# A change to a kernel

A Trainium2 kernel in raw Bass. Each change is traced through the code before it is run; then its result is given, and at the end why.

## The inputs

From the reference program:

~~~python
D_MODEL = 1024
BATCH = 1
SEQ = 1024
DEPTH = 1
PLE_DIM = 256
BLOCK = 128
EPS = 1e-6
ROPE_THETA = 10000.0
RET_HEADS = 4
RET_DK = 128
RET_DV = 128
RET_QKW = RET_HEADS * RET_DK
RET_VW = RET_HEADS * RET_DV
SGU_GROUPS = 4
SGU_GROUP_CH = 128
SGU_WIDTH = SGU_GROUPS * SGU_GROUP_CH
ATT_HEADS = 8
ATT_KV_HEADS = 2
ATT_DH = 64
ATT_GROUP = ATT_HEADS // ATT_KV_HEADS
ATT_QW = ATT_HEADS * ATT_DH
ATT_KVW = ATT_KV_HEADS * ATT_DH
WINDOW = 128
NEG_INF = -1e30
PEER_HEADS = 8
PEER_KEYS = 128
PEER_EXPERTS = PEER_KEYS * PEER_KEYS
PEER_QDIM = 256
PEER_TOPK = 16
IN_WIDTHS = (RET_QKW, RET_QKW, RET_VW, RET_VW,
             SGU_WIDTH, SGU_WIDTH,
             ATT_QW, ATT_KVW, ATT_KVW,
             D_MODEL, D_MODEL, D_MODEL)
D_IN = sum(IN_WIDTHS)
kernel_name = 'hybrid_retention_sgu_swa_peer_encoder'
_drawn_inputs = setup_inputs
def setup_inputs(seed: int = 0) -> dict:
    key = jax.random.key(seed)
    ks = jax.random.split(key, 26)
    nrm = lambda k, shp, sc: jax.random.normal(k, shp, jnp.float32) * sc
    gain = lambda k, shp: 1.0 + 0.05 * jax.random.normal(k, shp, jnp.float32)
    base_decay = jnp.log(2.0 ** (5.0 + jnp.arange(RET_HEADS, dtype=jnp.float32)) - 1.0)
    return {
        'x': nrm(ks[0], (BATCH, SEQ, D_MODEL), 1.0),
        'p': nrm(ks[1], (DEPTH, BATCH, SEQ, PLE_DIM), 1.0),
        'norm_mix': gain(ks[2], (DEPTH, D_MODEL)),
        'w_in': nrm(ks[3], (DEPTH, D_MODEL, D_IN), D_MODEL ** -0.5),
        'ret_decay': base_decay[None, None, :] + nrm(ks[4], (DEPTH, 2, RET_HEADS), 0.1),
        'ret_norm': gain(ks[5], (DEPTH, RET_VW)),
        'sgu_ln_g': gain(ks[6], (DEPTH, SGU_WIDTH)),
        'sgu_ln_b': nrm(ks[7], (DEPTH, SGU_WIDTH), 0.05),
        'sgu_w': nrm(ks[8], (DEPTH, SGU_GROUPS, BLOCK, BLOCK), BLOCK ** -0.5),
        'sgu_b': 1.0 + nrm(ks[9], (DEPTH, SGU_GROUPS, BLOCK), 0.1),
        'att_q_norm': gain(ks[10], (DEPTH, ATT_DH)),
        'att_k_norm': gain(ks[11], (DEPTH, ATT_DH)),
        'att_sink': nrm(ks[12], (DEPTH, ATT_HEADS), 0.5),
        'w_proj_ret': nrm(ks[13], (DEPTH, RET_VW, D_MODEL), RET_VW ** -0.5),
        'w_proj_sgu': nrm(ks[14], (DEPTH, SGU_WIDTH, D_MODEL), SGU_WIDTH ** -0.5),
        'w_proj_att': nrm(ks[15], (DEPTH, ATT_QW, D_MODEL), ATT_QW ** -0.5),
        'w_out': nrm(ks[16], (DEPTH, D_MODEL, D_MODEL), D_MODEL ** -0.5),
        'norm_ffn': gain(ks[17], (DEPTH, D_MODEL)),
        'peer_wq': nrm(ks[18], (DEPTH, D_MODEL, PEER_HEADS * PEER_QDIM), D_MODEL ** -0.5),
        'peer_keys': nrm(ks[19], (DEPTH, PEER_HEADS, 2, PEER_KEYS, PEER_QDIM // 2), (PEER_QDIM // 2) ** -0.5),
        'peer_u': nrm(ks[20], (DEPTH, PEER_EXPERTS, D_MODEL), D_MODEL ** -0.5),
        'peer_v': nrm(ks[21], (DEPTH, PEER_EXPERTS, D_MODEL), PEER_HEADS ** -0.5),
        'norm_ple': gain(ks[22], (DEPTH, D_MODEL)),
        'ple_gate': nrm(ks[23], (DEPTH, D_MODEL, D_MODEL), D_MODEL ** -0.5),
        'ple_proj': nrm(ks[24], (DEPTH, PLE_DIM, D_MODEL), PLE_DIM ** -0.5),
    }
def setup_inputs(seed=0):
    import zlib
    import numpy as np
    out = dict(_drawn_inputs(seed))
    spreads = {}
    factors = {'att_q_norm': 6.827, 'att_k_norm': 6.717, 'att_sink': 8.0, 'norm_ple': 6.931}
    for name, (base, spread) in spreads.items():
        noise = np.random.default_rng([zlib.crc32(name.encode()), seed]).standard_normal(out[name].shape)
        drawn = base * np.exp(spread * noise) if base else spread * noise
        out[name] = __import__('jax').numpy.asarray(drawn.astype(out[name].dtype))
    for name, factor in factors.items():
        out[name] = (out[name] * factor).astype(out[name].dtype)
    return out
~~~

## The kernel

This version passes the check below. Parts that the changes do not touch are left out, as marked.

~~~python
from contextlib import ExitStack
import numpy as np
import concourse.bass as bass
from concourse import mybir
from concourse.alu_op_type import AluOpType as ALU
F32 = mybir.dt.float32
BF16 = mybir.dt.bfloat16
U32 = mybir.dt.uint32
ACT = mybir.ActivationFunctionType
AX = mybir.AxisListType
P = 128
S, D = 1024, 1024
T = S // P
DC = D // P
assert DC == T
EPS = 1e-6
RH, RD = 4, 128
RW = RH * RD
G, GC = 4, 128
AH, AKV, AD = 8, 2, 64
AW, AKW = AH * AD, AKV * AD
WIN = 3 * P
NEG = -1e30
PH, PK, PC, TOPK = 8, 128, 128, 16
NSEL = PH * TOPK
CAND = TOPK * TOPK
PLE = 256
HB = 512
KEPT = 3
# ... lines 30 to 36 stand in the diff
    def new(self, nc, name):
        self.taken.append((name, nc.alloc_semaphore(name)))
        return self.taken[-1][1]
    def prime(self, nc):
        for name, semaphore in self.taken:
            if not name.rstrip("0123456789").endswith(("_in", "_step")):
                nc.gpsimd.sem_inc(semaphore, FIRST)
        nc.all_engine_barrier()
    def clear(self, nc):
        nc.clear_and_free_semaphores([semaphore for _, semaphore in self.taken])
        nc.all_engine_barrier()
        self.taken = []
class Order:
    def __init__(self, eng, sem):
        self.eng, self.sem, self.n = eng, sem, 0
    def __call__(self, ins):
        ins.then_inc(self.sem, 1)
        self.n += 1
        self.eng.wait_ge(self.sem, self.n)
    def hold(self):
        self.eng.sem_inc(self.sem, 1)
        self.n += 1
    def turn(self):
        self.hold()
        self.eng.sem_clear(self.sem)
        self.n = 0
def ring(eng, ins, sem, value):
    ins.then_inc(sem, 1)
    eng.wait_ge(sem, value + FIRST)
def wide(ap, n):
    return ap.unsqueeze(2).to_broadcast([ap.shape[0], ap.shape[1], n])
def over(ap, n):
    return ap.unsqueeze(1).to_broadcast([ap.shape[0], n, ap.shape[1]])
def matmuls(pe, out, pairs):
    for n, (lhsT, rhs) in enumerate(pairs):
        last = pe.matmul(out, lhsT, rhs, start=(n == 0), stop=(n == len(pairs) - 1))
# ... lines 73 to 139 left out
        pb = lambda n, s: ctx.enter_context(nc.psum_tensor("k_" + n, s, F32))
# ... lines 141 to 333 left out
def branches_stage(nc, A, R, X):
    Q_A, Q_R, G_R = (n * HB for n in range(KEPT))
    with ExitStack() as ctx:
        sem = lambda n: R["semaphores"].new(nc, "b_" + n)
        sb = lambda n, s: ctx.enter_context(nc.sbuf_tensor("b_" + n, s, F32))
        pb = lambda n: ctx.enter_context(nc.psum_tensor("b_" + n, [P, HB], F32))
# ... lines 340 to 402 left out
        def _(pe):
# ... lines 404 to 437 left out
            def tile(t, before):
# ... lines 439 to 482 left out
                for out, done, left, right in ((p5, "inner_done", st, lambda hs: v[:, hs]), (p6, "cross_b_done", qt, lambda hs: R["state_b"][:, t + 1, hs]),
                                               (p7, "cross_f_done", qt, lambda hs: R["state_f"][:, t, hs])):
                    if out is p6:
                        pe.wait_ge(Z["states_ready"], 1 + FIRST)
                    if out is p7:
# ... lines 488 to 608 left out
                to(dve.tensor_reduce(small[:, 16:20], hv(tb[:]), AX.X, ALU.add), "ss_ready")
                masked(t, (4, 5))
                masked(t, (6, 7))
                step(dve.tensor_reduce(att[:, 0:AH], sc[:], AX.X, ALU.max))
                step(tt(att[:, 0:AH], att[:, 0:AH], R["sink"][:], ALU.max))
                step(tt(att[:, 3 * AH:4 * AH], R["sink"][:], att[:, 0:AH], ALU.subtract))
                to(dve.tensor_scalar(att[:, AH:2 * AH], att[:, 0:AH], -1.0, None, ALU.mult), "max_ready")
                dve.wait_ge(Z["rms_ready"], t + 1 + FIRST)
                step(dve.reciprocal(small[:, 20:24], small[:, 20:24]))
                dve.wait_ge(Z["silu_ready"], t + 1 + FIRST)
                step(tt(hv(tb[:]), hv(silu[:]), wide(small[:, 20:24], RD), ALU.mult))
                to(tt(ta[:], ta[:], tb[:], ALU.mult), "yr_ready")
            sb_ = lambda n: hv(R["state_b"][:, n, :])
            step(dve.memset(R["state_b"][:, T, :], 0.0))
            for t in range(T - 2, -1, -1):
                step(tt(hv(ta[:]), sb_(t + 2), wide(R["decays"][:, 32 + RH:32 + 2 * RH], RD), ALU.mult))
                last = tt(sb_(t + 1), sb_(t + 1), hv(ta[:]), ALU.add)
                if t:
                    step(last)
            ring(dve, last, Z["states_ready"], 1)
            dve.wait_ge(gain_in, 16)
            tiles(dve, tile)
            keep_retained(T - 1)
            keep_probs(T - 1, range(AH))
            attended(T - 1)
GROUPS = ((0, 1), (2, 3, 4), (5, 6, 7))
PAIRS = T * NSEL // 2
HEAD_PAIRS = TOPK // 2
RING = 4
CHUNK = 2048
UNITS = 6
DIAGS = 3
TENSOR_ROWS = 2 * ((1, 3, 5, 7),) + 3 * ((1, 3, 5, 6, 7),) + 3 * ((1, 2, 3, 5, 6, 7),)
ACCS = 3
SPARE = len(GROUPS[0])
PLE_TILES = ((0, 1), (2, 3, 4, 5, 6, 7))
# ... lines 645 to 651 stand in the diff
        self.n_pa, self.n_pb, self.chunk, self.n_chunks = n_pa, n_pb, chunk, n_chunks
        self.pa, self.pb = (), ()
        self.g, self.i, self.n, self.half, self.j, self.y, self.t = g, i, n, half, j, y, t
class Plan:
    def __init__(self):
        self.jobs, self.chunks, self.last_job = [], [], {}
        self.n_y = 0
        self.of = {}
        self.group(0)
        self.group(1)
        self.ple(PLE_TILES[0])
        self.group(2)
        self.ple(PLE_TILES[1])
        self.place()
        self.count()
        self.searches()
    def add(self, key, kind, us, pa=0, pb=0, chunk=None, n_chunks=0, **at):
        job = Job(kind, us, key, pa, pb, chunk, n_chunks, **at)
        self.jobs.append(job)
        self.of[(kind, *key)] = job
        return job
    def count(self):
        self.jobs.sort(key=lambda job: job.slot)
        self.at = [[] for _ in range(self.n_slots)]
        n_pa = n_pb = 0
        for job in self.jobs:
            job.pa, n_pa = tuple(range(n_pa, n_pa + job.n_pa)), n_pa + job.n_pa
            job.pb, n_pb = tuple(range(n_pb, n_pb + job.n_pb)), n_pb + job.n_pb
            for k in range(job.n_chunks):
                self.last_job[job.chunk + k] = job
            self.at[job.slot].append(job)
        self.tails, self.heads = ([[] for _ in range(self.n_slots)] for _ in range(2))
        for job in self.jobs:
            if job.head is not None and job.head < job.slot:
                self.tails[job.slot].append(job)
# ... lines 687 to 689 left out
    def take(self, source, *indices):
        first = len(self.chunks)
        self.chunks += [(source, n) for n in indices]
        return first
    def group(self, g):
        tiles = GROUPS[g]
        k = len(tiles)
        for kind, first in (("vs", 0), ("us", 2)):
            c = self.take("w_late", first, first + 1)
# ... lines 699 to 715 left out
        for half in range(2):
# ... lines 717 to 762 left out
    def place(self):
        slot, used = 0, 0.0
        jobs = iter([job for job in self.jobs if job.t is None])
        for job in jobs:
# ... lines 767 to 774 left out
        for key, after in OPENING:
            self.of[key].slot = slot + after
        self.first = slot + 6
        rest = [job for job in jobs if job.slot is None]
        us, at = 0.0, float(self.first)
        of_group = [sum(job.us for job in rest if job.g == g) for g in range(len(GROUPS))]
        rate = [PROLOGUE_US] + [0.0] * (len(GROUPS) - 1)
        begin = self.first + of_group[0] / PROLOGUE_US
        for g in range(1, len(GROUPS)):
            end = self.first + GROUPS[g][0] * NSEL // 2 - 2 * HEAD_PAIRS - 8
            rate[g] = of_group[g] / (end - begin)
            begin = self.first + len(PLE_TILES[0]) * NSEL // 2 + 8
        for job in rest:
            if job.g == 2:
                at = max(at, float(begin))
            at = max(at, float(self.earliest(job)))
            if job.n_chunks == 2:
                job.head = int(at)
                at += job.us / 2 / rate[job.g]
                job.slot = int(at)
                at += job.us / 2 / rate[job.g]
            else:
                job.slot = int(at)
                at += job.us / rate[job.g]
        self.end = self.first + PAIRS
        self.n_slots = self.end + 12
        self.place_ple()
    def ple(self, tiles):
        c = self.take("w_late", 34, 35, 36, 37)
        for t in tiles:
            self.add((t,), "hturn", 1.8, pb=2, t=t)
            for half in range(2):
                self.add((t, half), "pproj", 1.8, pb=1, t=t, half=half)
            for half in range(2):
                self.add((t, half), "pgate", 6.9, pa=1, chunk=c + 2 * half, n_chunks=2, t=t, half=half)
    def place_ple(self):
        free = 0
        for t in range(T):
            queries = [job.slot for job in self.jobs if job.kind == "query" and job.g <= (t not in PLE_TILES[0]) + 1]
# ... lines 814 to 820 stand in the diff
    def searches(self):
        self.order = [(t, h) for t in range(T) for h in range(PH)]
        self.parts, self.part_slot = [[] for _ in range(self.n_slots)], {}
        ready = lambda q: self.of["scored", self.order[q][0], self.order[q][1] // 2].slot + 1
        def put(slot, q, part):
            assert slot >= ready(q), (slot, q, ready(q))
            self.parts[slot].append((q, part))
            self.part_slot[q, part] = slot
        for q in range(2):
            for part, after in enumerate((-2, -2, -2, -1)):
                put(self.first + after + q, q, part)
        for q in range(2, T * PH):
            for part, after in enumerate((3, 4, 5, 7)):
                put(self.first + (q - 2) * HEAD_PAIRS + after, q, part)
def late_stage(nc, A, R, X):
    plan = Plan()
    with ExitStack() as ctx:
        sem = lambda n: R["semaphores"].new(nc, "l_" + n)
        sb = lambda n, s, d=F32: ctx.enter_context(nc.sbuf_tensor("l_" + n, s, d))
        psum = lambda n, s: ctx.enter_context(nc.psum_tensor("l_" + n, s, F32))
        K, K0 = max(len(g) for g in GROUPS), len(GROUPS[0])
        rows = sb("rows", [P, SLOTS, 2 * D])
        ring_rest = sb("ring", [P, RING - 2, CHUNK])
        xt = R["xt"]
        yt = sb("yt", [P, 2 * K * RW])
        merged = sb("merged", [P, K, D])
        ht, o = sb("ht", [P, D]), sb("o", [P, D])
        xn, acc = sb("xn", [P, 2, D]), sb("acc", [P, ACCS, D])
        sgk = sb("sgk", [P, 2 * PH * PK])
        gain = sb("gain", [P, D])
        p_t = sb("p_t", [P, 2, 2, P])
        diag = [sb(f"diag{n}", [P, P]) for n in range(DIAGS)]
        s_in = sb("s_in", [P, 2, 2, PK])
        hot = sb("hot", [P, TOPK, 2, TOPK])
        top, top_at, top_f = sb("top", [P, 2, TOPK]), sb("top_at", [P, 2, TOPK], U32), sb("top_f", [P, 2, TOPK])
        best, best_at = sb("best", [P, 2, TOPK]), sb("best_at", [P, TOPK], U32)
# ... lines 857 to 865 left out
        pb = [psum(f"pb{n}", [P, HB]) for n in range(4)]
# ... lines 867 to 880 left out
        wide_chunk = lambda first, c: chunk(first + c // 4).rearrange("p (c n) -> p c n", c=4)[:, c % 4, :]
# ... lines 882 to 885 left out
        turned = lambda g, i: (ht, o, gain)[i][:] if GROUPS[g] is last else xt[:, i, :]
# ... lines 887 to 900 left out
        row_in = [sem(f"row{n}_in") for n in range(SLOTS)]
# ... lines 902 to 919 left out
        def freed_pb(eng, n):
            eng.wait_ge(pb_free[n % 4], n // 4 + 1)
        def loaded(eng, n):
            wait(eng, ring_in[n % RING], (n // RING + (n % RING >= 2)) * 16)
        def pair_of(s):
            g = s - plan.first
            return g if 0 <= g < PAIRS else None
        @block.sync
        def _(sp):
# ... lines 929 to 954 left out
            def load_mixing(g):
                if g == 1:
                    sp.wait_ge(pb_done, plan.of["score", 0, 4 * len(GROUPS[0]) - 1].pb[0] + 1)
                if g == 2:
                    sp.wait_ge(pb_done, plan.of["pproj", PLE_TILES[0][-1], 1].pb[0] + 1)
# ... lines 960 to 978 left out
            def load_xn(t):
# ... lines 980 to 982 left out
                wait(sp, dot_done, (t - 1) * NSEL)
# ... lines 984 to 994 left out
            def load_p(t):
                if t > 1:
                    sp.wait_ge(pb_done, plan.of["pproj", t - 2, 1].pb[0] + 1)
# ... lines 998 to 1003 left out
                load_chunk(n)
            load_mixing(0)
            sp.dma_start(b_mix[:], A["sgu_b_col"]).then_inc(b_mix_in, 16)
            load_group(0)
            sp.dma_start(gain[:], A["norm_ffn"].partition_broadcast(P)).then_inc(gain_in, 16)
            chunks_at, scores_at, normed_at = ([[] for _ in range(plan.n_slots)] for _ in range(3))
            for g, group in enumerate(GROUPS):
                for i in range(len(group) if 0 < g < len(GROUPS) - 1 else 0):
                    normed_at[plan.of["out", g, 1, i].slot + 3].append((g, i))
            for n in range(RING, len(plan.chunks)):
                chunks_at[plan.last_job[n - RING].slot].append(n)
            for q, (t, h) in list(enumerate(plan.order))[2:]:
                scores_at[max(plan.part_slot[q - 2, 2] if q > 1 else 0, plan.of["scored", t, h // 2].slot)].append(q)
            for s in range(plan.n_slots):
                for g in range(len(GROUPS)):
                    if s == plan.of["proj", g, 1, len(GROUPS[g]) - 1].slot:
                        load_branch(g, 2)
                    if s == plan.of["turn", g, len(GROUPS[g]) - 1].slot:
                        load_x(g)
                        load_keys(g)
                    if g and s == plan.of["score", g - 1, 4 * len(GROUPS[g - 1]) - 1].slot:
                        load_group(g)
                    if g and s == (plan.of["score", 0, 4 * len(GROUPS[0]) - 1] if g == 1 else plan.of["pproj", PLE_TILES[0][-1], 1]).slot + 1:
                        load_mixing(g)
                for g, i in normed_at[s]:
                    store_normed(g, i)
                for q in scores_at[s]:
                    load_scores(q)
                for t in range(K0, last[0]):
                    g = [n for n, group in enumerate(GROUPS) if t in group][0]
                    stored = plan.of["out", g, 1, GROUPS[g].index(t)].slot + 5
                    if s == max(stored, plan.first - 1 if t < 2 else plan.first + (t - 1) * NSEL // 2 + 1):
                        load_xn(t)
                    given = plan.of["pgate", t - ACCS, 1].slot + 4 if t >= ACCS else 0
                    if s == max(stored, plan.first - 1 if t < 2 else plan.first + (t - 1) * NSEL // 2 + 9, given):
                        load_h(t)
# ... lines 1040 to 1046 stand in the diff
                            store_half(t, half)
                for n in range(len(PLE_TILES)):
                    if s == plan.of["score", n + 1, 4 * len(GROUPS[n + 1]) - 1].slot + 1:
                        load_wp(n)
            for n in range(ACCS):
                sp.wait_ge(out_done[n], len(range(n, T, ACCS)) * 32)
        @block.gpsimd
        def _(pool):
            def row(r):
                c, n = divmod(r, TOPK)
                if n == 0:
                    pool.wait_ge(chosen, c + 1)
                    pool.tensor_copy(at[:, c % 2, :], expert[:, c % 3, :]).then_inc(at_ready, 1)
                    pool.wait_ge(at_ready, c + 1)
                if r >= SLOTS:
                    if on_tensor(r - SLOTS):
                        pool.wait_ge(acc2_done, n_pe(r - SLOTS) + 1)
                    else:
                        pool.wait_ge(acc_done, n_dve(r - SLOTS) + 1)
                pool.indirect_dma_start(out=rows[:, r % SLOTS, :], out_offset=None, in_=A["peer_uv"],
                                        in_offset=bass.IndirectOffsetOnAxis(ap=at[:, c % 2, n:n + 1], axis=0)).then_inc(row_in[r % SLOTS], 16)
            for r in range(T * NSEL):
                row(r)
            for k in range(SLOTS):
                pool.wait_ge(row_in[k], len(range(k, T * NSEL, SLOTS)) * 16)
        @block.tensor
        def _(pe):
            def into_pa(n):
                wait(pe, pa_free[n % 2], n // 2)
                return pa[n % 2]
            def into_pb(n):
                wait(pe, pb_free[n % 4], n // 4)
                return pb[n % 4]
            def turn8(job, x_c):
                for half in range(2):
                    out = into_pb(job.pb[half])
# ... lines 1083 to 1120 left out
            def proj(job):
# ... lines 1122 to 1124 left out
                if br == 1:
                    freed_pb(pe, plan.of["yst", job.g, job.i].pb[0])
# ... lines 1127 to 1132 left out
            def out(job, whole):
                for n in plan.of["turn", job.g, job.i].pb:
                    freed_pb(pe, n)
                last = head(job, into_pb(job.pb[0])[:], mt(job.i), whole)
                if whole:
                    last.then_inc(pb_done, 1)
            def out_rest(job):
                tail(job, pb[job.pb[0] % 4][:], mt(job.i)).then_inc(pb_done, 1)
            def turn_normed(job):
                pe.wait_ge(xs_ready, sum(len(group) for group in GROUPS[:job.g]) + job.i + 1)
                turn8(job, lambda c: scaled(job.g, job.i)[:, c * P:(c + 1) * P])
            def query(job, whole):
                for n in plan.of["xt", job.g, job.i].pb:
                    freed_pb(pe, n)
                last = head(job, into_pa(job.pa[0])[:], turned(job.g, job.i), whole)
                if whole:
                    last.then_inc(pa_done, 1)
            def query_rest(job):
                tail(job, pa[job.pa[0] % 2][:], turned(job.g, job.i)).then_inc(pa_done, 1)
            def turn_query(job):
                freed_pa(pe, query_of[job.y].pa[0])
                o = into_pb(job.pb[0])
                for c in range(4):
                    last = pe.transpose(o[:, c * P:(c + 1) * P], q_of(job.y)[:, c * P:(c + 1) * P], R["ident"][:])
                last.then_inc(pb_done, 1)
            def score(job):
                pe.wait_ge(keys_in, 16 * (job.g + 1))
                freed_pb(pe, qturn_of[job.y].pb[0])
                o = into_pb(job.pb[0])
                for c in range(4):
                    last = pe.matmul(o[:, c * P:(c + 1) * P], qt_of(job.y)[:, c * P:(c + 1) * P], keys[:, job.j * 4 + c, :], start=True, stop=True)
                last.then_inc(pb_done, 1)
            def turn_sum(job):
                pe.wait_ge(h2_ready, job.t + 1)
                turn8(job, lambda c: sum_of(job.t)[:, c * P:(c + 1) * P])
            def project(job):
                n = [n for n, tiles in enumerate(PLE_TILES) if job.t in tiles][0]
                pe.wait_ge(wp_in, (n + 1) * 16)
                pe.wait_ge(pt_in[job.t % 2], (job.t // 2 + 1) * 16)
# ... lines 1172 to 1181 stand in the diff
                pe.wait_ge(diag_ready, n_pe(r) + 1)
                if first:
                    wait(pe, h2_ready, r // NSEL)
                for half in range(2):
                    hs = slice(half * HB, (half + 1) * HB)
                    ins = pe.matmul(acc2[:, hs], diag[n_pe(r) % DIAGS][:], rows[:, r % SLOTS, D + half * HB:D + (half + 1) * HB], start=first, stop=last)
                ins.then_inc(acc2_done, 1)
            query_of = {job.y: job for job in plan.jobs if job.kind == "query"}
            qturn_of = {job.y: job for job in plan.jobs if job.kind == "qturn"}
            rests = {"vs": gate_rest, "us": gate_rest, "gate": gate_rest, "out": out_rest, "query": query_rest, "pgate": gate_product_rest}
            programs = {"vs": gate, "us": gate, "mix": mix, "yst": turn_gated, "gate": gate, "proj": proj, "turn": turn, "out": out, "xt": turn_normed, "query": query, "qturn": turn_query, "score": score,
                        "hturn": turn_sum, "pproj": project, "pgate": gate_product}
            for s in range(plan.n_slots):
                g = pair_of(s - 1)
                if g is not None:
                    for r in (2 * g, 2 * g + 1):
                        if on_tensor(r):
                            weigh(r)
                for job in plan.tails[s]:
                    rests[job.kind](job)
                for job, partly in plan.heads[s]:
                    if job.n_chunks == 2:
                        programs[job.kind](job, not partly)
                    else:
                        programs[job.kind](job)
        @block.scalar
        def _(act):
            order = Order(act, act_step)
            def gelu_gated(job):
                act.wait_ge(pa_done, job.pa[0] + 1)
                wait(act, h_out[job.i], (nth(job.g, job.i) - 1 - (job.i < K0)) * 16)
                act.activation(vg(job.i) if job.kind == "vs" else ug(job.i), pa[job.pa[0] % 2][:], ACT.Gelu).then_inc(pa_free[job.pa[0] % 2], 1)
            def deviation(g, i):
                act.wait_ge(var_ready, number(g, i) + 1)
                act.activation(mv[:, i, 2:3], mv[:, i, 1:2], ACT.Sqrt, scale=1.0, bias=R["eps"][:]).then_inc(std_ready, 1)
# ... lines 1217 to 1224 left out
            def sigmoid_gate(job):
# ... lines 1226 to 1228 left out
                if job.g == 2 and job.n == 0:
                    act.wait_ge(pb_done, plan.of["pproj", PLE_TILES[0][-1], 1].pb[0] + 1)
                if job.n:
                    freed_pb(act, plan.of["proj", job.g, job.n - 1, job.i].pb[0])
# ... lines 1233 to 1238 left out
            def norm(g, i):
                k = sum(len(group) for group in GROUPS[:g]) + i
                freed_pb(act, plan.of["out", g, 1, i].pb[0])
# ... lines 1242 to 1248 left out
            def keep_normed(job):
                g, i = job.g, job.i
                if GROUPS[g] is not last:
# ... lines 1252 to 1268 left out
            def keep_scores(job):
# ... lines 1270 to 1276 left out
                freed_pb(act, n)
# ... lines 1278 to 1301 left out
                act.activation(o[:, job.half * HB:(job.half + 1) * HB], pa[n % 2][:], ACT.Sigmoid, scale=prms[:, 2:3]).then_inc(pa_free[n % 2], 1)
            def convert(q):
                act.wait_ge(parts_ready, q + 1)
                act.copy(part_f[:], part_u[:])
                act.mul(top_f[:, 0, :], top_at[:, 0, :], float(PK))
                act.copy(top_f[:, 1, :], top_at[:, 1, :]).then_inc(converted, 1)
            def exponentials(q):
                act.wait_ge(best_ready, q + 1)
                act.mul(total[:, q % 2, 0:1], best[:, q % 2, 0:1], -1.0).then_inc(neg_ready, 1)
                act.wait_ge(neg_ready, q + 1)
                act.activation(soft[:, q % 2, :], best[:, q % 2, :], ACT.Exp, bias=total[:, q % 2, 0:1], scale=1.0, accum_out=total[:, q % 2, 1:2]).then_inc(exp_ready, 1)
                act.wait_ge(exp_ready, q + 1)
            def share(q):
                act.wait_ge(sum_ready, q + 1)
                act.mul(gates[:, q % 3, :], soft[:, q % 2, :], total[:, q % 2, 2:3]).then_inc(gate_ready, 1)
                act.wait_ge(gate_ready, q + 1)
            def weights(g):
                c, k = divmod(g, HEAD_PAIRS)
                n = 2 * k
                act.wait_ge(dot_done, 2 * g + 2)
                act.activation(dots[:, n:n + 2], dots[:, n:n + 2], ACT.Gelu).then_inc(act_done, 1)
                act.wait_ge(act_done, g + 1)
                for r in (2 * g, 2 * g + 1) if on_tensor(2 * g) else (2 * g + 1, 2 * g):
                    m = r % TOPK
                    ins = act.mul(wts[:, m:m + 1], dots[:, m:m + 1], gates[:, c % 3, m:m + 1])
                    if on_tensor(r):
                        order(ins)
                        wait(act, acc2_done, n_pe(r) - DIAGS + 1)
                        act.mul(diag[n_pe(r) % DIAGS][:], R["ident"][:], wts[:, m:m + 1]).then_inc(diag_ready, 1)
                    else:
                        ins.then_inc(wts_ready, 1)
            qturn_of = {job.y: job for job in plan.jobs if job.kind == "qturn"}
            programs = {"vs": gelu_gated, "us": gelu_gated, "yst": keep_gated, "gate": sigmoid_gate, "turn": keep_merged, "xt": keep_normed, "query": keep_query, "qturn": keep_turned, "score": keep_scores,
                        "hturn": keep_sum, "pgate": sigmoid_sum}
            norms_at, deviations_at = ([[] for _ in range(plan.n_slots)] for _ in range(2))
            for g, group in enumerate(GROUPS):
# ... lines 1338 to 1346 stand in the diff
                for g, i in deviations_at[s]:
                    deviation(g, i)
                for g, i in norms_at[s]:
                    norm(g, i)
                for q, part in plan.parts[s - 1] if s else ():
                    if part == 2:
                        convert(q)
# ... lines 1354 to 1361 stand in the diff
        def _(dve):
            order = Order(dve, dve_step)
            tt = dve.tensor_tensor
            grid = lambda ap: ap.rearrange("p (a b) -> p a b", a=TOPK)
            square, hots = [P, TOPK, TOPK], [P, TOPK, 2, TOPK]
            def evacuate(n, ins):
                ins.then_inc(pb_free[n % 4], 1)
                freed_pb(dve, n)
            def variance(job):
                i = job.i
                freed_pa(dve, job.pa[0])
                dve.bn_stats(bn[:], vg(i)).then_inc(bn_step, 1)
                dve.wait_ge(bn_step, number(job.g, i) + 1)
                dve.bn_aggr(mv[:, i, 0:2], bn[:]).then_inc(var_ready, 1)
                dve.wait_ge(var_ready, number(job.g, i) + 1)
            def normalise(g, i):
                k = number(g, i)
                dve.wait_ge(std_ready, k + 1)
                order(dve.reciprocal(mv[:, i, 3:4], mv[:, i, 2:3]))
                order(dve.tensor_scalar(vg(i), vg(i), mv[:, i, 0:1], mv[:, i, 3:4], ALU.subtract, ALU.mult))
                dve.wait_ge(ln_in, (g + 1) * 32)
                order(tt(vg(i), vg(i), ln_g, ALU.mult))
                tt(vg(i), vg(i), ln_b, ALU.add).then_inc(vn_ready, 1)
                dve.wait_ge(vn_ready, k + 1)
            def gated(job):
                n, i = job.pb[0], job.i
                by_group = lambda ap: ap.rearrange("p (g n) -> p g n", g=G)
                dve.wait_ge(pb_done, n + 1)
                dve.wait_ge(b_mix_in, 16)
                evacuate(n, tt(by_group(vg(i)), by_group(pb[n % 4][:]), wide(b_mix[:], GC), ALU.add))
                freed_pa(dve, plan.of["us", job.g, i].pa[0])
                tt(ug(i), ug(i), vg(i), ALU.mult).then_inc(ys_ready, 1)
                dve.wait_ge(ys_ready, number(job.g, i) + 1)
            def merge(job):
                br, half = divmod(job.n, 2)
                m = merged[:, job.i, half * HB:(half + 1) * HB]
# ... lines 1398 to 1430 left out
            def output(t, half):
                hs, n = slice(half * HB, (half + 1) * HB), plan.of["pproj", t, half].pb[0]
# ... lines 1433 to 1444 left out
            def search_keys(q, half):
                if q < 2:
                    freed_pb(dve, plan.of["score", 0, 0].pb[0])
# ... lines 1448 to 1463 left out
                order(tt(hot[:], part_f[:].rearrange("p k a -> p a k").unsqueeze(3).to_broadcast(hots),
                         R["iota16"][:].unsqueeze(1).unsqueeze(1).to_broadcast(hots), ALU.is_equal))
                order(tt(hot[:], hot[:], top_f[:].unsqueeze(1).to_broadcast(hots), ALU.mult))
                ins = dve.tensor_reduce(expert[:, q % 3, :], hot[:].rearrange("p a k b -> p a (k b)"), AX.X, ALU.add)
                ins.then_inc(chosen, 1)
                dve.wait_ge(chosen, q + 1)
                dve.wait_ge(exp_ready, q + 1)
                dve.reciprocal(total[:, q % 2, 2:3], total[:, q % 2, 1:2]).then_inc(sum_ready, 1)
                dve.wait_ge(sum_ready, q + 1)
            def dot(r):
                t, n = r // NSEL, r % TOPK
                if r % NSEL == 0 and K0 <= t < last[0]:
                    dve.wait_ge(xn_in[t % 2], t // 2 * 16)
                dve.wait_ge(row_in[r % SLOTS], (r // SLOTS + 1) * 16)
                u = rows[:, r % SLOTS, 0:D]
                dve.scalar_tensor_tensor(out=u, in0=u, scalar=1.0, in1=xn_of(t), op0=ALU.mult, op1=ALU.mult,
                                         accum_out=dots[:, n:n + 1]).then_inc(dot_done, 1)
            def weigh(r):
                t, n = r // NSEL, r % TOPK
                dve.wait_ge(wts_ready, n_dve(r) + 1)
                wait(dve, acc_done, n_dve(r))
                if r % NSEL == 0 and K0 <= t < last[0]:
                    dve.wait_ge(acc_in[t % ACCS], (t // ACCS + (t % ACCS >= K0)) * 16)
                dve.scalar_tensor_tensor(out=sum_of(t), in0=rows[:, r % SLOTS, D:2 * D], scalar=wts[:, n:n + 1], in1=sum_of(t),
                                         op0=ALU.mult, op1=ALU.add).then_inc(acc_done, 1)
            def finish(t):
                dve.wait_ge(acc_done, n_dve((t + 1) * NSEL))
                dve.wait_ge(acc2_done, n_pe((t + 1) * NSEL))
                tt(sum_of(t), sum_of(t), acc2[:], ALU.add).then_inc(h2_ready, 1)
                dve.wait_ge(h2_ready, t + 1)
            programs = {"vs": variance, "mix": gated, "proj": merge, "out": add_input, "hturn": reciprocal_rms}
            scales_at, normed_at = ([[] for _ in range(plan.n_slots)] for _ in range(2))
            for g, group in enumerate(GROUPS):
                for i in range(len(group)):
                    normed_at[plan.of["vs", g, i].slot + 3].append((g, i))
# ... lines 1499 to 1504 stand in the diff
                    normalise(g, i)
# ... lines 1506 to 1514 stand in the diff
                        if not on_tensor(r):
                            weigh(r)
                if g is not None and (2 * g + 2) % NSEL == 0:
                    finish(2 * g // NSEL)
                for t in range(T):
                    for half in range(2):
                        if s == plan.of["pgate", t, half].slot + 2:
                            output(t, half)
                for q, part in plan.parts[s]:
                    if part < 2:
                        search_keys(q, part)
                    else:
                        (search_pairs, choose)[part - 2](q)
SPILLS = {"xnt": [T, P, DC * P], "v": [T, P, RW], "kt": [T, P, RW], "yt": [T, P, 2 * RW], "h": [T, P, D], "xn": [T, P, D],
          "s": [T, P, 2 * PH * PK]}
def build_program(nc, A, X=None):
    if X is None:
        X = {n: nc.dram_tensor(f"kept_{n}", s, F32).ap() for n, s in SPILLS.items()}
    with ExitStack() as ctx:
        R = {"semaphores": Semaphores()}
        for n, s, d in (("ident", [P, P], F32), ("eps", [P, 1], F32), ("col_ple", [P, DC], F32), ("iota16", [P, TOPK], F32)):
            R[n] = ctx.enter_context(nc.sbuf_tensor("all_" + n, s, d))
        R["ring"] = ctx.enter_context(nc.sbuf_tensor("all_ring", [P, 2, CHUNK], F32))
        R["xt"] = ctx.enter_context(nc.sbuf_tensor("all_xt", [P, max(len(group) for group in GROUPS), D], F32))
        with ExitStack() as mixers:
            for n, s in (("col_mix", [P, DC]), ("col_ret", [P, RH]), ("sink", [P, AH]), ("decays", [P, 40]), ("decay_mask", [P, RH, P]), ("state_f", [P, T + 1, RW]), ("state_b", [P, T + 1, RW]), ("ka_t", [P, T + 2, P]), ("va", [P, T + 2, AKW]),
                         ("w_branches", [P, DC, KEPT * HB])):
                R[n] = mixers.enter_context(nc.sbuf_tensor("mix_" + n, s, F32))
            keys_stage(nc, A, R, X)
            R["semaphores"].clear(nc)
            branches_stage(nc, A, R, X)
            R["semaphores"].clear(nc)
        late_stage(nc, A, R, X)
def constants():
    def rotary(dim):
# ... lines 1550 to 1572 left out
    w = np.asarray(w_in[0])
    offs = np.cumsum([0, RW, RW, RW, RW, G * GC, G * GC, AW, AKW, AKW, D, D, D])
    q_r, k_r, v_r, g_r, u_s, v_s, q_a, k_a, v_a, g0, g1, g2 = (w[:, offs[n]:offs[n + 1]] for n in range(12))
    heads = [n // 2 + (AH // AKV) * (n % 2) for n in range(AH)]
    by_head = [slice(n * AD, (n + 1) * AD) for n in heads]
    q_a = np.concatenate([q_a[:, s] for s in by_head], axis=1)
    wpa = np.concatenate([np.asarray(w_proj_att[0])[s] for s in by_head], axis=0)
    def quarters(w):
        w = np.asarray(w).reshape(-1, 4, P, HB).transpose(0, 2, 1, 3)
        return [part.reshape(P, CHUNK) for part in w]
    late = quarters(v_s) + quarters(u_s)
    for n in range(UNITS):
        br, half = divmod(n, 2)
        cols = slice(half * HB, (half + 1) * HB)
        late += quarters((g0, g1, g2)[br][:, cols])
        late += quarters((np.asarray(w_proj_ret[0]), np.asarray(w_proj_sgu[0]), wpa)[br][:, cols])
    for w_square in (np.asarray(w_out[0]), np.asarray(peer_wq[0]), np.asarray(ple_gate[0])):
        for column in range(0, w_square.shape[1], HB):
            late += quarters(w_square[:, column:column + HB])
    arrays = {
        "x": c(np.asarray(x[0]).reshape(T, P, D)),
        "p_t": c(np.asarray(p[0, 0]).reshape(T, P, 2, P).transpose(0, 3, 2, 1)),
        "w_keys": chunks(np.concatenate([k_r, v_r, k_a, v_a], axis=1)),
        "w_branches_kept": c(np.concatenate([q_a, q_r, g_r], axis=1).reshape(DC, P, KEPT * HB)),
        "w_late": np.stack(late),
        "ple_proj": chunks(ple_proj[0]),
        "peer_keys_t": c(np.asarray(peer_keys[0]).reshape(2 * PH, PK, PC).transpose(2, 0, 1)),
        "peer_uv": np.concatenate([peer_u[0], peer_v[0]], axis=1),
        "norm_mix_col": col(norm_mix[0]), "ret_norm_col": col(ret_norm[0]), "norm_ple_col": col(norm_ple[0]), "norm_ffn": np.asarray(norm_ffn[0]),
        "ret_decay": np.asarray(ret_decay[0]).reshape(2 * RH), "att_sink": np.asarray(att_sink[0])[heads],
        "att_q_norm": np.asarray(att_q_norm[0]), "att_k_norm": np.asarray(att_k_norm[0]),
        "sgu_ln_g": np.asarray(sgu_ln_g[0]), "sgu_ln_b": np.asarray(sgu_ln_b[0]),
        "sgu_w_t": c(np.asarray(sgu_w[0]).transpose(2, 0, 1)), "sgu_b_col": c(np.asarray(sgu_b[0]).T),
    }
    return {n: c(a) for n, a in (arrays | constants()).items()}
def kernel(**inputs):
# ... lines 1609 to 1615 stand in the diff
    r = run_bass_kernel_spmd(nc, [{f"in_{n}": a for n, a in arrays.items()}], core_ids=[0])
    return r.results[0]["out"].reshape(1, S, D)
~~~

## The check

Each version is built for the chip and then run in the instruction-level simulator with its race detector on. The run must end, and the outputs must be finite and agree with the reference within bounds. A version can fail by a data race, a semaphore race, a deadlock, NaN or inf, wrong values, a read of memory that it has not written, or a refusal by the build. The simulator fills memory that was never written with NaN and refuses most reads of bytes that still belong to an earlier tile. The race detector takes semaphore waits and drains, with what follows from them, as order. Queue order serves between TensorE's matmuls and transposes, except in the row-tile case below; on another engine it does not order a compute instruction's write after an earlier compute instruction's read, whatever the distance. It also counts as data races, when nothing orders them, two engines on one PSUM bank and 32-partition quadrant, reads included; two matmuls from different row tiles of one tiling mode into one bank and quadrant; and two Pool instructions in which different Q7 cores both read or both write the same 16 partitions, the cores being counted from each operand's start partition. A wait on an engine's compute instruction covers its earlier compute instructions. Most reads of SBUF or PSUM bytes last written under another tensor's name are refused, padding included.

## Change 1, to the kernel above

~~~diff
--- before.py
+++ after.py
@@ -30,7 +30,8 @@
 NR = 4 * (RD // 2)
 NA = 2 * (AD // 2)
 FIRST = 1
-SLOTS = 11
+SLOTS = 12
+SCRATCH = 8192
 class Semaphores:
     def __init__(self):
         self.taken = []
@@ -645,7 +646,7 @@
 PROLOGUE_US = 6.5
 OPENING = ((("xt", 0, 0), 0), (("query", 0, 0), 1), (("xt", 0, 1), 1), (("qturn", 0, 0), 2), (("score", 0, 0), 3), (("query", 0, 1), 4), (("query", 0, 2), 5))
 def on_tensor(r):
-    return r % 8 in TENSOR_ROWS[r // NSEL]
+    return r % 8 in TENSOR_ROWS[r // NSEL] and r != T * NSEL - 1
 class Job:
     def __init__(self, kind, us, at, n_pa, n_pb, chunk, n_chunks, g=None, i=None, n=None, half=None, j=None, y=None, t=None):
         self.kind, self.us, self.at, self.slot, self.head = kind, us, at, None, None
@@ -814,7 +815,7 @@
             slot = max(self.first + (t + 1) * NSEL // 2, max(queries) + 12, free)
             self.of["hturn", t].slot = slot + 1
             for half in range(2):
-                self.of["pproj", t, half].slot = slot + 2
+                self.of["pproj", t, half].slot = slot + 2 if t < T - 1 else slot - 3
                 self.of["pgate", t, half].head = slot + 3 + 2 * half
                 self.of["pgate", t, half].slot = slot + 4 + 2 * half
             free = slot + 8
@@ -1040,7 +1041,7 @@
                 for n in chunks_at[s]:
                     load_chunk(n)
                 for t in range(T):
-                    if s == plan.of["hturn", t].slot - 3:
+                    if s == plan.of["pproj", t, 0].slot - 4:
                         load_p(t)
                     for half in range(2):
                         if s == plan.of["pgate", t, half].slot + 2:
@@ -1172,10 +1173,10 @@
                 hs = slice(job.half * HB, (job.half + 1) * HB)
                 matmuls(pe, into_pb(job.pb[0])[:], [(p_t[:, job.t % 2, k, :], wp[:, k, hs]) for k in range(2)]).then_inc(pb_done, 1)
             def gate_product(job, whole):
-                for n in plan.of["hturn", job.t].pb:
-                    freed_pb(pe, n)
+                freed_pb(pe, plan.of["hturn", job.t].pb[0])
                 head(job, into_pa(job.pa[0])[:], ht, whole)
             def gate_product_rest(job):
+                freed_pb(pe, plan.of["hturn", job.t].pb[1])
                 tail(job, pa[job.pa[0] % 2][:], ht).then_inc(pa_done, 1)
             def weigh(r):
                 first, last = n_pe(r) == n_pe(r // NSEL * NSEL), n_pe(r) + 1 == n_pe((r // NSEL + 1) * NSEL)
@@ -1338,9 +1339,14 @@
                 for i in range(len(group)):
                     deviations_at[plan.of["vs", g, i].slot + 2].append((g, i))
                     norms_at[plan.of["out", g, 1, i].slot + (2 if g else 2 + i)].append((g, i))
+            def weights_of(s):
+                if pair_of(s) is not None:
+                    weights(pair_of(s))
             for s in range(plan.n_slots):
                 if s % 8 == 0:
                     order.turn()
+                if s > plan.first:
+                    weights_of(s)
                 for job in plan.at[s - 1] if s else ():
                     if job.kind in programs:
                         programs[job.kind](job)
@@ -1354,8 +1360,8 @@
                         exponentials(q)
                     if part == 3:
                         share(q)
-                if pair_of(s) is not None:
-                    weights(pair_of(s))
+                if s == plan.first:
+                    weights_of(s)
             for i in range(K):
                 act.wait_ge(h_out[i], (nth(len(GROUPS) - 2, i) - (i < K0)) * 16)
         @block.vector
@@ -1499,6 +1505,9 @@
                     scales_at[plan.of["out", g, 1, i].slot + (3 if g else 2 + 2 * i)].append((g, i))
             for s in range(plan.n_slots):
                 order.turn()
+                if pair_of(s) is not None:
+                    dot(2 * pair_of(s))
+                    dot(2 * pair_of(s) + 1)
                 for g, i in scales_at[s]:
                     scale(g, i)
                 for g, i in normed_at[s]:
@@ -1506,9 +1515,6 @@
                 for job in plan.at[s - 1] if s else ():
                     if job.kind in programs:
                         programs[job.kind](job)
-                if pair_of(s) is not None:
-                    dot(2 * pair_of(s))
-                    dot(2 * pair_of(s) + 1)
                 g = pair_of(s - 1)
                 if g is not None:
                     for r in (2 * g, 2 * g + 1):
@@ -1609,7 +1615,7 @@
     import concourse.bacc as bacc
     from concourse.bass_utils import run_bass_kernel_spmd
     arrays = layout(**inputs)
-    nc = bacc.Bacc("TRN2", target_bir_lowering=False, num_devices=1)
+    nc = bacc.Bacc("TRN2", target_bir_lowering=False, num_devices=1, dynamic_dma_scratch_size=SCRATCH)
     A = {n: nc.dram_tensor(f"in_{n}", a.shape, mybir.dt.from_np(a.dtype), kind="ExternalInput").ap() for n, a in arrays.items()}
     A["out"] = nc.dram_tensor("out", (T, P, D), F32, kind="ExternalOutput").ap()
     build_program(nc, A)
~~~

### Trace

**Step 1. The hunks in order.**
- `SLOTS` goes from 11 to 12: `rows`, `row_in` and every `% SLOTS`. `SCRATCH = 8192` is a new name.
- `on_tensor` excludes r = 1023: `TENSOR_ROWS`, the counts, `diag`, `acc2`, `wts_ready`.
- `pproj` for tile 7 goes to slot-3: pb numbers and `pb_done`/`pb_free` order.
- `load_p` is keyed to `pproj.slot - 4`: `p_t`, `pt_in`.
- The `gate_product` head waits for `hturn.pb[0]` only; the rest waits for `pb[1]`. Touches `ht`.
- ScalarE: `weights` moves to the start of a slot, except at `plan.first`.
- VectorE: the two `dot` calls move to the start of a slot.
- The builder gets `dynamic_dma_scratch_size=SCRATCH`.

**Step 2. Space.** `rows` is `[P, SLOTS, 2 * D]` in F32, 8192 bytes per slot and partition: 90112 becomes 98304. The Trainium skill's SBUF page gives a 16 KiB per-partition DMA descriptor scratch; 8192 leaves 8192 bytes free. Growth and release cancel exactly. Is the smaller ring enough? One gather moves 128 rows of 8 KiB, a few hundred 16-byte descriptors, against 16 partitions × 8192 bytes for a ring. That is ample by arithmetic, although how the builder divides the area is not printed.

**Step 3. Twelve slots on the Pool queue.** Row 12 reuses slot 0 and waits for row 0 through `acc_done` or `acc2_done`. Row 1023 uses slot 3 and waits for row 1011. Does a wait on `acc2_done` also cover the write by `dot` into `u`? The matmul waits for `diag_ready`, ScalarE made it after `dot_done`, so yes. Can `at[:, c % 2, :]` be rewritten while head c-2 is still being gathered? Its last row is 16c-17. It was waited for when row 16c-5 was issued, before the copy at row 16c. Closed. The final waits use `range(k, T * NSEL, SLOTS)` and follow the new count. `row11_in` ends in `_in`, so `prime` would skip it, as it would the others; the late stage does not call `prime`.

**Step 4. Row 1023.** 1023 % 8 = 7, formerly TensorE. Pair 511 is (1022, 1023). 1022 % 8 = 6 is in the last tuple, so `on_tensor(2 * g)` is true and the order is 1022, then 1023. Row 1022 fills a `diag`; row 1023 takes the else arm and increments `wts_ready`. VectorE `weigh(1023)` waits for `n_dve(1023) + 1`, and `finish(7)` waits for `n_dve(1024)` and `n_pe(1024)`. On TensorE `last` becomes true at 1022. The definitions of `n_pe` and `n_dve` are left out; if they count `on_tensor`, all of this agrees.

**Step 5. `dot` first on VectorE.** In slot s it needs `row_in` for rows 2g and 2g+1. Pool needs rows 2g-12 and 2g-11 finished, which are pair g-6, weighed in slot s-5. It also needs `chosen` for its head: head 0 in slot first-1, head 1 in slot first against use at first+8, head q in first+8(q-2)+7 against first+8q. No cycle.

Does `dot` overwrite `dots[:, n]` while ScalarE still reads row r-16? That row is eight slots back. The `weigh` calls of the last few slots waited for `wts_ready` of later rows; in the densest tiles rows 0 and 4 of each eight still go to VectorE. A wait on a later ScalarE compute instruction covers its earlier compute instructions. Ordered.

Could `scale` of the same slot produce the `xn` that `dot` now reads too early? For group 0 the opening places `xt` (0,1) five slots before `first`, and it waits for `xs_ready`. For tiles 5 to 7 the group is rated to end about 24 slots before use. The prologue slot lines are left out, but tile 0 and 1 are bounded by that opening.

**Step 6. `weights` first on ScalarE.** At slot s it waits for `dot_done` 2g+2, now the first work of VectorE slot s. With only one side moved, `reciprocal_rms` in VectorE slot s could have needed ScalarE's `keep_sum` of slot s; with both moved, `dot` needs no ScalarE work of slot s.

It also waits for `acc2_done` of the tensor row three back. Tile 5 pattern 1,2,3,5,6,7: row 7 needs row 3, row 5 needs row 1, row 3 needs the previous 7, row 1 the previous 5. Each is pair s-2, weighed by TensorE at the head of slot s-1. A TensorE job in slot s-1 may wait for a pa bank freed by ScalarE programs of slot s. Those now stand behind `weights(s)`, which needs only the head of TensorE slot s-1 and VectorE through the two `dot` calls of slot s. `finish` in slot s-1 also needs only the head of TensorE slot s-1. No cycle.

**Step 7. Gates.** Is `share(q)` still before its readers? It runs at ScalarE slot first+8(q-1) for q ≥ 2, eight slots ahead. Head 1: first+1 against first+8. Head 0: `share(0)` is in slot `first` itself, exactly the excepted slot, where `weights_of` stays at the end. `choose(1)` in VectorE slot first needs `exp_ready` 2, made in ScalarE slot first before its weights. Rewriting `gates[:, q % 3, :]` follows the last read of head q-3 by more than eight slots, with `act_done` waits between. `wts` rewriting is ordered by `dot_done`, which follows the earlier `weigh`.

**Step 8. `pproj` of tile 7.** Slot 6 is about first+448, so slot 7 = first+512. Then `pproj` is at +509, `hturn` at +513, the heads at +515 and +517. The sort gives `pproj` numbers n and n+1, `hturn` n+2 and n+3. `pproj` reuses banks of `hturn` 6; `hturn` reuses those of `pproj` 6, evacuated by `output` near first+456. Four banks suffice, and `pb_done` follows the sorted order. The input `p_t` does not depend on `h2_ready`.

**Step 9. `load_p`.** For t < 7, slot+2-4 = slot-2 equals the old slot+1-3. For t = 7 it is first+505, four slots ahead of the matmul. It waits for `pproj` of tile 5, long done; `pt_in[1]` reaches 64 = (7//2+1)*16.

**Step 10. Split wait on `ht`.** Each chunk from `quarters` holds four 128-row blocks, so the head should read `ht` columns 0 to 511, filled from `pb[0]`; the rest reads 512 to 1023 after `pb[1]`. Is the head ever whole? `head` is always one slot before `slot`, so it is partial every time. The bodies of `head` and `keep_sum` are left out; the printed packing supports the division.

**Step 11. Weighing.** No fault was found. The riskiest new access is the early head read of `ht`, closed by `freed_pb(pe, plan.of["hturn", job.t].pb[0])` together with the four-block chunks. The likeliest residue lies in the hidden counts or the halved scratch. The forecast is a pass.

Verdict before the run: it passes the check (chance of passing: 88 in 100).

### Result

The version passed the check. It also gave the right result on a Trainium2 chip.

## Why change 1 passed

A near version read memory that it had not written, or went out of bounds:

~~~text
RuntimeError: Attempt to read data for sbuf tensor l_gates (id: 100) accessed memory that's uninitialized
~~~

From that version to this one:

~~~diff
--- before.py
+++ after.py
@@ -1340,9 +1340,12 @@
                     deviations_at[plan.of["vs", g, i].slot + 2].append((g, i))
                     norms_at[plan.of["out", g, 1, i].slot + (2 if g else 2 + i)].append((g, i))
+            def weights_of(s):
+                if pair_of(s) is not None:
+                    weights(pair_of(s))
             for s in range(plan.n_slots):
                 if s % 8 == 0:
                     order.turn()
-                if pair_of(s) is not None:
-                    weights(pair_of(s))
+                if s > plan.first:
+                    weights_of(s)
                 for job in plan.at[s - 1] if s else ():
                     if job.kind in programs:
@@ -1358,4 +1361,6 @@
                     if part == 3:
                         share(q)
+                if s == plan.first:
+                    weights_of(s)
             for i in range(K):
                 act.wait_ge(h_out[i], (nth(len(GROUPS) - 2, i) - (i < K0)) * 16)
@@ -1501,4 +1506,7 @@
             for s in range(plan.n_slots):
                 order.turn()
+                if pair_of(s) is not None:
+                    dot(2 * pair_of(s))
+                    dot(2 * pair_of(s) + 1)
                 for g, i in scales_at[s]:
                     scale(g, i)
@@ -1508,7 +1516,4 @@
                     if job.kind in programs:
                         programs[job.kind](job)
-                if pair_of(s) is not None:
-                    dot(2 * pair_of(s))
-                    dot(2 * pair_of(s) + 1)
                 g = pair_of(s - 1)
                 if g is not None:
~~~

The easiest place to break is ScalarE slot `plan.first`. `weights(0)` reads `gates[:, c % 3, m:m + 1]` with c = 0, and only `share(0)` writes it. `put(self.first + after + q, q, part)` with after = -1 and q = 0 puts part 3 of head 0 in slot first-1. ScalarE runs `plan.parts[s - 1]`, so `share(0)` falls in slot first itself. `weights` waits for `dot_done`, `act_done`, `act_step` and sometimes `acc2_done`, never for `gate_ready`. Only ScalarE program order, with the `gate_ready` wait inside `share`, puts the write before the read.

The near version called `weights(pair_of(s))` at the head of every slot, the first included, so it read `gates` before any write. The message names `l_gates` as uninitialized, which fits exactly. The passing version keeps slot first at the end through `if s == plan.first:` and moves the call only under `if s > plan.first:`. Later heads have room: `share(1)` runs in slot first+1 against first use at first+8, and for q ≥ 2 `share(q)` runs at first+8(q-1) against first+8q. The rule, that a buffer is written before it is read, comes from the message; the order comes from the code. The VectorE `dot` move does not touch `gates`.

The trace in hindsight. The forecast was right. Step 7 decided it: it placed `share(0)` in slot `first`, "exactly the excepted slot", and found the slack of heads 1 and later, which is what the near run confirms from the other side. Step 11 named the early `ht` read as the riskiest access, while the near version failed at `gates`. Steps 4 and 10 rested on left-out lines, the definitions of `n_pe` and `n_dve` and the bodies of `head` and `keep_sum`; step 2 rested on an estimate of the ring. The passing simulator run settles the counts and the `ht` split for the checker. The correct run on the chip is evidence that the halved scratch suffices there.

To carry over. When a consumer is moved ahead of its producer's place in a software-pipelined slot on the same engine, work out for the first item in which slot the producer runs. The opening items may be scheduled with no slack although later ones have eight slots.
